# Conditioned transformer block with gated sparse attention, S5 scan and MLP

A Trainium2 kernel in Tile, and a series of changes to it. Each change is traced through the code, then its result is given.

The kernel runs one list of `units`: each loads a weight tile into a `raw` slot; the tile of a GEMM unit is split into `hi` and `lo` parts and feeds three matmuls per block on TensorE, with up to `SPLIT = 2` GEMM units held back in `ready`. Between units, `run_units` steps the generators in `bgs`, which build the S5 branch, prepare the compression, run the scan, load the attention inputs and compute attention, each from its `start` unit to its `end` unit. Large SBUF regions such as `RX`, `RB0` and `RB1` and the PSUM tags `T0`, `T12` and `T3` have one slot each and are handed from phase to phase. Projections go through DRAM scratch such as `d_q`, `d_v` and `d_g` and come back in `attn_setup` and `load_tb`. Tile draws the dependencies and slot releases from the order of the code and places the semaphore waits.

## The inputs

The reference program's inputs, by name, type and shape:

~~~text
x: float32 [1, 256, 2048]
c: float32 [1, 2048]
w_ada: float32 [1, 2048, 12288]
b_ada: float32 [1, 12288]
g_mix: float32 [1, 2048]
w_in: float32 [1, 2048, 11312]
w_ck1: float32 [1, 32, 128, 128]
w_ck2: float32 [1, 128, 128]
pe_ck: float32 [1, 32, 128]
w_cv1: float32 [1, 32, 128, 128]
w_cv2: float32 [1, 128, 128]
pe_cv: float32 [1, 32, 128]
a_re: float32 [1, 128, 64]
a_im: float32 [1, 128, 64]
log_dt: float32 [1, 128]
b_re: float32 [1, 128, 64, 16]
b_im: float32 [1, 128, 64, 16]
c_re: float32 [1, 128, 16, 64]
c_im: float32 [1, 128, 16, 64]
d_skip: float32 [1, 2048]
w_glu: float32 [1, 2048, 2048]
b_glu: float32 [1, 2048]
w_out: float32 [1, 2048, 2048]
g_mlp: float32 [1, 2048]
w_up: float32 [1, 2048, 8192]
w_down: float32 [1, 8192, 2048]
g_final: float32 [2048]
~~~

## The kernel

This version passes the check below. Parts that the changes do not touch are left out, as marked.

~~~python
from contextlib import ExitStack
import numpy as np
import concourse.bass as bass
import concourse.tile as tile
from concourse import mybir
from concourse._compat import with_exitstack
FT = mybir.dt.float32
FR = mybir.dt.float32r
I32 = mybir.dt.int32
AF = mybir.ActivationFunctionType
OP = mybir.AluOpType
AX = mybir.AxisListType
D = 2048
SEQ = 256
DFF = 8192
NH = 16
HD = 128
NG = 4
EPS = 1e-6
MAGIC = 12582912.0
C_Q, C_KC, C_KS, C_VS, C_KW, C_VW, C_GT, C_SSM, C_GA, C_GB = (
    0, 2048, 3072, 3584, 4096, 4608, 5120, 5168, 7216, 9264)
A_SH1, A_SC1, A_GT1, A_SH2, A_SC2, A_GT2 = (i * D for i in range(6))
RAW, HI, LO = 4, 3, 3
SPLIT = 2
ADA2 = [0, 16, 16, 16, 32, 16]
ADA_PE = (0, 1, 2, 3, 4, 5)
SCAN_END = 0.5
ATTN_WAIT = 4
AS0, AS1 = 2, 13
FIN_GAP = 2
LO_FIRST = False
S5_POOL = False
LD0, LD1, P10, P11, P1N, IDLE = 10, 40, 16, 10, 138, 4
KX = 30
IDLE2 = 4
CHUNKS = [(0, 2), (2, 4), (4, 8), (8, 12), (12, 16)]
LEAD, TAIL = 2, 4
PASS = (2, 3, 0, 1)
def constants():
    m = np.zeros((128, 464), np.float32)
    m[:, 0:128] = np.eye(128, dtype=np.float32)
    causal = np.where(np.arange(128)[None, :] <= np.arange(128)[:, None], 0.0, -1e30)
    end = np.arange(16) * 16 + 31
    ok0 = (end[None, :] <= np.arange(128)[:, None]) & (np.arange(16) < 15)[None, :]
    ok1 = (end[None, :] <= 128 + np.arange(128)[:, None]) & (np.arange(16) < 15)[None, :]
    m[:, 128:144] = np.where(ok0, 0.0, -1e30)
    m[:, 144:272] = causal
    m[:, 272:400] = causal
    m[:, 400:416] = np.where(ok1, 0.0, -1e30)
    m[:, 416:432] = ok0
    m[:, 432:448] = ok1
    m[0::32, 448] = 1.0
    m[:, 449] = 1.0
    return m
@with_exitstack
def block_kernel(ctx, tc, cst_in, x, c, w_ada, b_ada, g_mix, w_in, w_ck1, w_ck2, pe_ck,
                 w_cv1, w_cv2, pe_cv, a_re, a_im, log_dt, b_re, b_im, c_re, c_im, d_skip,
                 w_glu, b_glu, w_out, g_mlp, w_up, w_down, g_final, out):
    nc = tc.nc
    V, A, PE = nc.vector, nc.scalar, nc.tensor
    cp = ctx.enter_context(tc.tile_pool(name="const", bufs=1))
    rp = ctx.enter_context(tc.tile_pool(name="regions", bufs=1))
    wp = ctx.enter_context(tc.tile_pool(name="weights", bufs=1))
    sp = ctx.enter_context(tc.tile_pool(name="staging", bufs=1))
    pp_ = ctx.enter_context(tc.tile_pool(name="psum", bufs=1, space=bass.MemoryType.PSUM))
    dp = ctx.enter_context(tc.tile_pool(name="scratch", bufs=1, space=bass.MemoryType.DRAM))
    def bank(tag):
        return pp_.tile([128, 512], FT, tag=tag, name=tag)
    def pair_bank():
        return pp_.tile([128, 2, 512], FT, tag="T12", name="T12")
    def stage():
        return sp.tile([128, 512], FT, tag="st", name="st", bufs=3)
    def big4():
        return sp.tile([128, 1024], FT, tag="s4", name="s4", bufs=2)
    def region(tag, n):
        return rp.tile([128, n], FT, tag=tag, name=tag)
    def scratch(name, shape):
        return dp.tile(shape, FT, tag=name, name=name)
    def fr(ap):
        return ap.bitcast(FR)
    def copy(out, in_, scale=1.0):
        A.activation(out=out, in_=in_, func=AF.Copy, scale=scale)
    def tt(out, a, b, op):
        V.tensor_tensor(out=out, in0=a, in1=b, op=op)
    def ts(out, a, s1, op1, s2=None, op2=None):
        if s2 is None:
            V.tensor_scalar(out=out, in0=a, scalar1=s1, scalar2=None, op0=op1)
        else:
            V.tensor_scalar(out=out, in0=a, scalar1=s1, scalar2=s2, op0=op1, op1=op2)
    def stt(out, a, s, b, op0, op1):
        V.scalar_tensor_tensor(out=out, in0=a, scalar=s, in1=b, op0=op0, op1=op1)
# ... lines 93 to 95 left out
    cst = cp.tile([128, 464], FT, name="cst")
# ... lines 97 to 104 left out
    cols1 = cp.tile([128, 128], FT, name="cols1")
    cols2 = cp.tile([128, 64], FT, name="cols2")
    gmix_c, bada_c = cols1[:, 16:32], cols1[:, 32:128]
    gmlp_c, bglu_c, dskip_c, gfin_c = (cols2[:, 16 * i:16 * i + 16] for i in range(4))
    cond = cp.tile([128, 16], FT, name="cond")
    s1 = cp.tile([128, 16], FT, name="s1")
    sh1 = cp.tile([128, 16], FT, name="sh1")
    ada2 = cp.tile([128, 64], FT, name="ada2")
    gt1_c, sh2_c, sc2_c, gt2_c = (ada2[:, 16 * i:16 * i + 16] for i in range(4))
    s2 = cp.tile([128, 16], FT, name="s2")
    hb = cp.tile([128, 16], FT, name="hb")
    rbc = cp.tile([128, 256], FT, name="rbc")
    lam = cp.tile([128, 2, 64], FT, name="lam")
    l2r = cp.tile([128, 64], FT, name="l2r")
    l2i = cp.tile([128, 2, 64], FT, name="l2i")
    gates = cp.tile([128, 2, 48], FT, name="gates")
    small = cp.tile([128, 8], FT, name="small")
# ... lines 122 to 141 left out
    now = [0]
    def defer(n, fn):
        later.setdefault(now[0] + n, []).append(fn)
    def raw_tile():
        return wp.tile([128, 1024], FT, tag="raw", name="raw", bufs=RAW)
    def hi_tile():
        return wp.tile([128, 1024], FR, tag="hi", name="hi", bufs=HI)
    def lo_tile():
        return wp.tile([128, 1024], FR, tag="lo", name="lo", bufs=LO)
    class Unit:
        def __init__(self, srcs, run, gemm=True, xprep=None, width=1024):
            self.srcs, self.do, self.gemm, self.xprep, self.width = srcs, run, gemm, xprep, width
        def load(self):
            self.raw = raw_tile()
            for view, src in self.srcs:
                nc.sync.dma_start(out=view(self.raw), in_=src)
        def prep(self):
            if self.gemm:
# ... lines 160 to 162 left out
        def prep_lo(self):
            if self.gemm:
                w = self.width
                self.lo = lo_tile()[:, :w]
                tt(self.lo, self.raw[:, :w], self.hi.bitcast(FT), OP.subtract)
            if self.xprep:
                self.xs = self.xprep()
    def run_units(bgs):
        n = len(units)
        for b in bgs:
            b["done"] = 0
        ready = []
        loaded = count = 0
        gemms = np.cumsum([u.gemm for u in units])
        def run_next():
            u = ready.pop(0)
            u.do(u)
        for i, u in enumerate(units):
            now[0] = u.index = i
            while loaded < min(n, i + RAW):
                units[loaded].load()
                loaded += 1
            u.prep()
            if LO_FIRST:
                u.prep_lo()
            if u.gemm:
                ready.append(u)
                if len(ready) > SPLIT:
                    run_next()
            else:
                u.do(u)
            if not LO_FIRST:
                u.prep_lo()
            for fn in later.pop(i, []):
                fn()
            count += u.gemm
            for b in bgs:
                if b["start"] <= i:
                    if b.get("tick"):
                        span, at = b["end"] - b["start"] + 1, i - b["start"] + 1
                    else:
                        b.setdefault("from", count - 1)
                        span, at = max(1, gemms[min(b["end"], n - 1)] - b["from"]), count - b["from"]
                    want = min(b["total"], -(-b["total"] * at // span))
                    while b["done"] < want:
                        b["done"] += 1
                        next(b["gen"], None)
                    if i >= b["end"]:
                        for _ in b["gen"]:
                            pass
        while ready:
            now[0] += 1
            run_next()
        for i in sorted(later):
            for fn in later.pop(i):
                fn()
    def gemm_pass(src, col0, kts, ncol, k_first, k_last, xs, banks, finish, xprep=None, halves=None):
        per = 1024 // ncol
        nb = ncol // 256
        made = {}
        out_units = []
        def src_of(kt0):
            if halves is None:
                if per == 1:
                    return [(lambda r: r, src[kt0 * 128:(kt0 + 1) * 128, col0:col0 + ncol])]
                v = src[kt0 * 128:(kt0 + per) * 128, col0:col0 + ncol].rearrange("(k p) n -> p k n", p=128)
                return [(lambda r: r.rearrange("p (k n) -> p k n", k=per), v)]
            return [((lambda r, j=j: r[:, 512 * j:512 * j + 512]),
                     src[kt0 * 128:(kt0 + 1) * 128, h:h + 512]) for j, h in enumerate(halves)]
        def run(u, kt0):
            if kt0 == kts[0]:
                made["b"] = [bank(t) for t in banks]
            lo = u.lo
            for j in range(ncol // 128):
                o = made["b"][j // 2][:, (j % 2) * 256:(j % 2) * 256 + 256]
                for t in range(per):
                    kt = kt0 + t
                    xh, xl = u.xs if u.xprep else (xs[0][:, kt, :], xs[1][:, kt, :])
                    at = slice(t * ncol + j * 128, t * ncol + j * 128 + 128)
                    first, last = kt == kts[0], kt == kts[-1]
                    PE.matmul(out=o, lhsT=u.hi[:, at], rhs=xh, start=first and j % 2 == 0, stop=False,
                              skip_group_check=True)
                    PE.matmul(out=o, lhsT=u.hi[:, at], rhs=xl, start=False, stop=False, skip_group_check=True)
                    PE.matmul(out=o, lhsT=lo[:, at], rhs=xh, start=False, stop=last, skip_group_check=True)
                if kt0 + per - 1 == kts[-1] and j % 2 == 1:
                    finish(j // 2, made["b"][j // 2])
        for kt0 in kts[::per]:
            units_kt = Unit(src_of(kt0), lambda u, k=kt0: run(u, k),
                            xprep=(lambda k=kt0: xprep(k)) if xprep else None)
            out_units.append(units_kt)
        return out_units
    BA = ["A0", "A1", "A2", "A3"]
# ... lines 255 to 363 left out
    def x_chain(xs, r2):
        tmp_sq = tmp[:, 0:2048]
        dg = stage()
        for t in range(2):
            for k in range(0, 16, 4):
                ps = bank(BA[(k // 4) % 4])
                for j in range(4):
                    PE.transpose(ps[:, j * 128:j * 128 + 128], xs[:, t, (k + j) * 128:(k + j + 1) * 128], ident)
                V.tensor_copy(out=xT[:, k:k + 4, t * 128:t * 128 + 128], in_=ps.rearrange("p (k t) -> p k t", k=4))
                if k == 4:
                    A.activation(out=tmp_sq, in_=xs[:, t, :], func=AF.Square, accum_out=small[:, t:t + 1])
                    yield
            yield
        ts(small[:, 0:2], small[:, 0:2], 1.0 / D, OP.mult, EPS, OP.add)
        rstd(small[:, 2:4], small[:, 0:2], small[:, 4:6])
        for t in range(2):
            ts(dg[:, t * 128:t * 128 + 128], ident, small[:, 2 + t:3 + t], OP.mult)
        yield
        ps = bank("A0")
        for t in range(2):
            PE.matmul(out=ps[:, t * 128:t * 128 + 128], lhsT=ones, rhs=dg[:, t * 128:t * 128 + 128],
                      start=t == 0, stop=True, skip_group_check=True)
        V.tensor_copy(out=rbc, in_=ps[:, 0:256])
        ps = bank("A1")
        PE.transpose(ps[:, 0:64], r2[0:64, :], ident[0:64, 0:64])
        V.tensor_copy(out=cols2, in_=ps[:, 0:64])
        ts(hb, bglu_c, 0.5, OP.mult)
        yield
    def keep_x():
        nc.gpsimd.dma_start(out=d_xT, in_=xT)
        yield
# ... lines 395 to 401 left out
    G = nc.gpsimd if S5_POOL else V
    def gt(out, a, b, op):
        G.tensor_tensor(out=out, in0=a, in1=b, op=op)
# ... lines 405 to 437 left out
    def s5_loads():
        nc.sync.dma_start(out=ldt, in_=log_dt[0].rearrange("(q g) -> q g", g=2))
        nc.sync.dma_start(out=are, in_=a_re[0].rearrange("(q g) p -> q (g p)", g=2))
        nc.sync.dma_start(out=aim, in_=a_im[0].rearrange("(q g) p -> q (g p)", g=2))
        yield
        for i, a in enumerate((c_re, c_im)):
            for g in range(2):
                nc.sync.dma_start(out=rcw[:, i, :, 64 * g:64 * g + 64],
                                    in_=a[0].rearrange("(k g) c p -> (g c) k p", k=16))
                yield
        for i, a in enumerate((b_re, b_im)):
            nc.sync.dma_start(out=rbw[:, i, :], in_=a[0].rearrange("(q g) p c -> q (g p c)", g=2))
            yield
    def s5_prep():
# ... lines 452 to 546 left out
        pb, turn = pair_bank(), [0]
        def half():
            turn[0] += 1
            return pb[:, turn[0] % 2, :]
        ps = half()
        for i, a in enumerate((lr, li, cr, ci, q2r, q2i)):
            PE.transpose(ps[:, 64 * i:64 * i + 64], a, ident[0:64, 0:64])
        yield
        coef = cp.tile([128, 2, 64], FT, tag="t1", name="coef")
# ... lines 556 to 561 left out
        yield
        dm = rs2.rearrange("p (r q n) -> p r q n", r=2, q=64)
        for r_ in range(2):
            for b in range(4):
                ps = half()
                for j in range(4):
                    PE.transpose(ps[:, j * 128:j * 128 + 128], rcw[:, r_, 4 * b + j, :], ident)
                yield
                for g in range(2):
                    o = dm[64 * g:64 * g + 64, r_, 16 * b:16 * b + 16, 16 * g:16 * g + 16]
                    i_ = ps[64 * g:64 * g + 64, :].rearrange("p (q g c) -> p q g c", q=16, g=2)[:, :, g, :]
                    copy(o, i_, scale=1.0 if r_ == 0 else -1.0)
                yield
        nc.gpsimd.dma_start(out=d_c[:, 0:2, :], in_=rs2.rearrange("p (r n) -> p r n", r=2))
        xb = [tmp[:, 1024 * i:1024 * i + 1024].rearrange("p (q c) -> p q c", c=16) for i in range(4)]
        for r_ in range(2):
            for b in range(2):
                ps = half()
                for j in range(8):
                    cc = 8 * b + j
                    PE.transpose(ps[:, 64 * j:64 * j + 64],
                                 rbw[:, r_, :].rearrange("q (n c) -> q n c", c=16)[:, :, cc], ident[0:64, 0:64])
                yield
                V.tensor_copy(out=xb[r_][:, :, 8 * b:8 * b + 8], in_=ps.rearrange("p (c q) -> p q c", c=8))
                yield
        t4 = big4().rearrange("p (q c) -> p q c", c=16)
        def cmul(o, z, w):
# ... lines 589 to 600 left out
        for i in range(2):
            bd = big4()
            nc.gpsimd.memset(bd, 0.0)
            bds.append(bd.rearrange("p (w r n) -> p w r n", w=4, r=2))
        yield
        for _ in range(IDLE):
            yield
        un["k0"] = cp.tile([128, 512], FT, tag="k0", name="k0")
        for pc in range(8):
# ... lines 610 to 632 left out
            yield
            copy(un["k0"][:, 64 * pc:64 * pc + 64], kps[:, 0:64])
            o = rb[pc // 4][:, 1024 * (pc % 4):1024 * (pc % 4) + 1024]
            for wh in range(2):
                ps = half()
                for w in range(2):
                    for r_ in range(2):
# ... lines 640 to 645 left out
        for qh in range(2):
            qs = slice(32 * qh, 32 * qh + 32)
            wr, wi = (lam[:, i, qs].unsqueeze(2).to_broadcast([128, 32, 32]) for i in range(2))
            for i, op in enumerate((OP.add, OP.subtract)):
                gt(em[:, i, qs], dm[:, i, qs], wr, OP.mult)
                yield
                gt(t4b, dm[:, 1 - i, qs], wi, OP.mult)
                yield
                gt(em[:, i, qs], em[:, i, qs], t4b, op)
                yield
        nc.gpsimd.dma_start(out=d_c[:, 2:4, :], in_=tmp.rearrange("p (r n) -> p r n", r=2))
        yield
    def s5_inputs():
        u = un["u"]
        bl = [t.rearrange("p (w r n) -> p w r n", r=2, n=128) for t in rb]
        def load(c4):
            stk = big4().rearrange("p (k w c) -> p k w c", k=4, w=2)
            for w in range(2):
                for h in range(2):
                    for a in range(2):
                        A.dma_start(out=stk[64 * h + 32 * a:64 * h + 32 * a + 32, :, w, :],
                                            in_=u[64 * w + 32 * h:64 * w + 32 * h + 32, 4 * c4:4 * c4 + 4, a, :])
            return stk
        un["stk"] = [load(0), load(1)]
        yield
        def go():
            yield from e_steps(un["stk"], load, u, bl)
        un["E"] = go()
    def e_steps(stks, load, u, bl):
        un["X"] = region("RX", 16384)
        X = un["X"].rearrange("p (c r q) -> p c r q", r=2, q=64)
        un["Xv"] = X
        for c4 in range(4):
            stk = stks[c4]
            for k in range(4):
                if k % 2 == 0:
                    ps = [bank("T0"), bank("T3")]
                else:
                    pb = pair_bank()
                    ps = [pb[:, 0, :], pb[:, 1, :]]
                gw = (4 * c4 + k) * 2
# ... lines 687 to 692 left out
                for w in range(2):
                    for h in range(2):
                        copy(X[:, :, :, 2 * (gw + w) + h].rearrange("p c r -> p r c"),
                             ps[h][:, w * 256:w * 256 + 256].rearrange("p (r c) -> p r c", r=2))
                if k == 3 and c4 < 2:
                    stks.append(load(c4 + 2))
                yield
    def s5_scan():
        X = un["Xv"]
        t1 = cp.tile([128, 2, 64], FT, name="t1", tag="t1", bufs=1)
        t2 = cp.tile([128, 2, 64], FT, name="t2", tag="t2", bufs=1)
        lr = l2r.unsqueeze(1).to_broadcast([128, 2, 64])
        for k in range(1, 128):
            p = X[:, k - 1]
            tt(t1, p, lr, OP.mult)
            tt(t2, p[:, ::-1, :], l2i, OP.mult)
            tt(t1, t1, X[:, k], OP.add)
            tt(X[:, k], t1, t2, OP.add)
            yield
    def s5_outputs():
        cm = []
        for i in range(2):
            rc = region(f"RB{i}", 4096)
            nc.gpsimd.dma_start(out=rc.rearrange("p (r n) -> p r n", r=2), in_=d_c[:, 2 * i:2 * i + 2, :])
            cm.append(rc.rearrange("p (r q n) -> p r q n", r=2, q=64))
        X, u, k0 = un["Xv"], un["u"], un["k0"]
        yield
        yield
        for ct in range(16):
            ps = bank("T0") if ct % 2 == 0 else pair_bank()[:, 0, :]
            for j in range(4):
                b = slice(32 * j, 32 * j + 32)
                PE.matmul(out=ps[b, 0:128], lhsT=k0[b, ct * 32:ct * 32 + 32], rhs=u[b, ct, 0, :],
                          start=True, stop=False, tile_position=(32 * j, 32 * j), skip_group_check=True)
            for r_ in range(2):
                for j in range(4):
                    b = slice(32 * j, 32 * j + 32)
                    PE.matmul(out=ps[b, 1:128], lhsT=cm[1][:, r_, 4 * ct + j, :], rhs=X[:, 0:127, r_, 4 * ct + j],
                              start=False, stop=r_ == 1, tile_position=(0, 32 * j), skip_group_check=True)
            for r_ in range(2):
                for j in range(4):
                    b = slice(32 * j, 32 * j + 32)
                    PE.matmul(out=ps[b, 128:256], lhsT=cm[0][:, r_, 4 * ct + j, :], rhs=X[:, :, r_, 4 * ct + j],
                              start=False, stop=r_ == 1, tile_position=(0, 32 * j), skip_group_check=True)
            st = stage()[:, 0:256]
            uf = u[:, ct].rearrange("p a c -> p (a c)")
            stt(st, uf, dskip_c[:, ct:ct + 1], ps[:, 0:256], OP.mult, OP.add)
            A.activation(out=u[:, ct].rearrange("p a c -> p (a c)").rearrange("p (c a) -> p a c", a=2),
                         in_=st.rearrange("p (a c) -> p a c", a=2), func=AF.Gelu_apprx_tanh)
            yield
        un["ys"] = un["r"].rearrange("p (k t) -> p k t", k=16)
    def vs_units():
        made = {}
# ... lines 746 to 764 left out
    def gate_unit():
        def run(u):
# ... lines 767 to 776 left out
            def fin():
# ... lines 778 to 780 left out
                ts(gates.rearrange("p i n -> p (i n)"), p2[:, 0:96], 0.5, OP.mult, 0.5, OP.add)
            defer(1, fin)
        return [Unit([(lambda r: r[:, 0:768].rearrange("p (k n) -> p k n", n=48),
                       w_in[0, :, C_GT:C_GT + 48].rearrange("(k p) n -> p k n", p=128))], run, width=768)]
# ... lines 785 to 794 left out
    def ada2_units(vec, half, tag):
        off = (A_GT1, A_SH2, A_SC2, A_GT2)[vec] + 1024 * half
        hold = {}
        def run(u, kt):
            if kt == 0:
                hold["a"] = big4()
                ts(hold["a"], u.raw, cond[:, 0:1], OP.mult)
            else:
                stt(hold["a"], u.raw, cond[:, kt:kt + 1], hold["a"], OP.mult, OP.add)
            if kt == 15:
                defer(FIN_GAP, fin1)
        def fin1():
            ps = bank(tag)
            for i in range(2):
                PE.matmul(out=ps[32 * i:32 * i + 32, :], lhsT=ones32, rhs=hold["a"][:, 512 * i:512 * i + 512],
                          start=True, stop=True, tile_position=(0, 32 * i))
            hold["s"] = stage()
            copy(hold["s"][0:64], ps[0:64, :])
            defer(FIN_GAP, fin2)
        def fin2():
            ps = bank(tag)
            for j in range(4):
                PE.transpose(ps[:, 64 * j:64 * j + 64], hold["s"][0:64, 128 * j:128 * j + 128], ident[0:64, 0:64])
            k0 = 16 * vec + 8 * half
            bk = 32 + 16 * vec + 8 * half
            tt(ada2[:, k0:k0 + 8].rearrange("p (h j) -> p h j", h=2),
               ps[:, 0:256].rearrange("p (j h n) -> p h j n", j=4, h=2)[:, :, :, 0],
               bada_c[:, bk:bk + 8].rearrange("p (h j) -> p h j", h=2), OP.add)
            if vec == 2 and half == 1:
                stt(s2, sc2_c, 1.0, gmlp_c, OP.add, OP.mult)
        return [Unit([(lambda r: r, w_ada[0, kt * 128:(kt + 1) * 128, off:off + 1024])],
                     lambda u, k=kt: run(u, k), gemm=False) for kt in range(16)]
    def ada2_pe_units(vec, quarter):
        off = (A_GT1, A_SH2, A_SC2, A_GT2)[vec] + 512 * quarter
        hold = {}
        def run(u, j, half):
            hold[half] = u.raw
            if half == 0:
                return
            if j == 0:
# ... lines 835 to 842 left out
            if j == 3:
                defer(1, fin)
        def fin():
            ps = bank("T3")
# ... lines 847 to 851 left out
            tt(ada2[:, k0:k0 + 4], ada2[:, k0:k0 + 4], bada_c[:, 32 + k0:36 + k0], OP.add)
            if vec == 2 and quarter == 3:
                stt(s2, sc2_c, 1.0, gmlp_c, OP.add, OP.mult)
        return [Unit([(lambda r: r.rearrange("p (k n) -> p k n", k=8),
                       w_ada[0, 1024 * half:1024 * half + 1024, off + 128 * j:off + 128 * j + 128].rearrange(
                           "(k p) n -> p k n", p=128))], lambda u, j=j, half=half: run(u, j, half), gemm=False)
                for j in range(4) for half in range(2)]
    at = {}
    def attn_setup():
        r = region("RX", 16384)
        at["r"] = r
        at["q"] = r[:, 0:4096].rearrange("p (h t) -> p h t", h=16)
        at["v"] = r[:, 4096:6144].rearrange("p (t s n) -> p t s n", t=2, s=2)
        at["K"] = r[:, 6144:8256].rearrange("p (g n) -> p g n", g=4)
        at["m"] = r[:, 8256:12352].rearrange("p (h t) -> p h t", h=16)
        at["free"] = r[:, 12352:16384]
        for i, n in enumerate(("tA", "tB")):
            at[n] = region(f"RB{i}", 4096).rearrange("p (h t) -> p h t", h=16)
        nc.sync.dma_start(out=at["K"][:, :, 0:16], in_=d_kc.rearrange("p (g n) -> p g n", g=4))
        vc = cp.tile([128, 512], FT, tag="k0", name="vc")
        nc.sync.dma_start(out=vc[0:32], in_=d_vc)
        at["vc"] = vc.rearrange("p (g n) -> p g n", g=4)
        for g in range(4):
            hs_ = slice(4 * g, 4 * g + 4)
            nc.sync.dma_start(out=at["q"][:, hs_, :], in_=d_q[:, hs_, :])
            for s in range(2):
                nc.sync.dma_start(
                    out=at["K"][:, g, 16:528].rearrange("p (t s n) -> p t s n", t=2, s=2)[:, :, s, :],
                    in_=d_k[:, 4 * s + g, :].rearrange("p (t n) -> p t n", t=2))
            yield
            nc.sync.dma_start(out=at["v"][:, :, :, 128 * g:128 * g + 128], in_=d_v[:, :, :, 128 * g:128 * g + 128])
            nc.sync.dma_start(out=at["tA"][:, hs_, :], in_=d_g[:, hs_, :])
            yield
            yield
    def load_tb():
        for g in range(4):
            hs_ = slice(4 * g, 4 * g + 4)
            nc.sync.dma_start(out=at["tB"][:, hs_, :], in_=d_g[:, 16 + 4 * g:20 + 4 * g, :])
            yield
    cz = {}
    def compress_setup():
        cz["w2"] = rx[:, 0:256]
        pe = rx[0:64, 256:384]
        nc.gpsimd.dma_start(out=pe[0:32], in_=pe_ck[0])
        nc.gpsimd.dma_start(out=pe[32:64], in_=pe_cv[0])
        nc.gpsimd.dma_start(out=cz["w2"][:, 0:128], in_=w_ck2[0])
        nc.gpsimd.dma_start(out=cz["w2"][:, 128:256], in_=w_cv2[0])
        yield
        ps = bank("T0")
        PE.transpose(ps[:, 0:64], pe, ident[0:64, 0:64])
        pet = rx[:, 384:448]
        V.tensor_copy(out=pet, in_=ps[:, 0:64])
        yield
        mv = rx[:, 4096:7936].rearrange("p (s v o g n) -> p s v o g n", s=2, v=2, o=16, g=4)
        tk = part[2].rearrange("p (k t) -> p k t", k=8)
        for s in range(2):
            for v in range(2):
                pb = pet[:, 32 * s + 16 * v:32 * s + 16 * v + 16]
                for g in range(4):
                    tt(mv[:, s, v, :, g, :].rearrange("p o n -> p n o"),
                       tk[:, 4 * s + g, 16 * v:16 * v + 240].rearrange("p (n l) -> p n l", l=16),
                       pb.unsqueeze(1).to_broadcast([128, 15, 16]), OP.add)
                    if g % 2:
                        yield
        cz["t"] = mv
    def compress_units():
        hold = {}
        res = []
        for l0 in range(0, 32, 8):
            for s, w in enumerate((w_ck1, w_cv1)):
# ... lines 922 to 937 left out
                res.append(Unit([(lambda r: r.rearrange("p (l e) -> p l e", l=8),
                                  w[0, l0:l0 + 8].rearrange("l d e -> d l e"))], run, gemm=False))
        def fin1():
            hid = rx[:, 512:640]
            V.memset(hid, 0.0)
            for i in range(2):
                A.activation(out=hid[64 * i:64 * i + 60, :], in_=hold["ps"][64 * i:64 * i + 60, 0:128],
                             func=AF.Gelu_apprx_tanh)
            hv = rx[:, 768:896].rearrange("p (g n) -> p g n", g=4)
            V.memset(rx[:, 640:960], 0.0)
            defer(1, lambda: fin2(hid, hv))
        def fin2(hid, hv):
            ht = rx[:, 640:768]
            kc = rx[:, 896:960].rearrange("p (g n) -> p g n", g=4)
            ps = bank("T0")
            PE.transpose(ps[:, 0:128], hid, ident)
            V.tensor_copy(out=ht[:, 0:60], in_=ps[:, 0:60])
            V.tensor_copy(out=hv[:, :, 0:15], in_=ps[:, 64:124].rearrange("p (g n) -> p g n", g=4))
            defer(1, lambda: fin3(ht, hv, kc))
        def fin3(ht, hv, kc):
            ps = bank("T0")
            PE.matmul(out=ps[:, 0:60], lhsT=cz["w2"][:, 0:128], rhs=ht[:, 0:60], start=True, stop=True)
            V.tensor_copy(out=kc[:, :, 0:15], in_=ps[:, 0:60].rearrange("p (g n) -> p g n", g=4))
            nc.gpsimd.dma_start(out=d_kc, in_=rx[:, 896:960])
            ps = bank("T3")
            for g in range(4):
                PE.matmul(out=ps[0:32, 128 * g:128 * g + 128], lhsT=hv[:, g, :], rhs=cz["w2"][:, 128:256],
                          start=g == 0, stop=True, skip_group_check=True)
            vc = rx[0:32, 960:1472]
            copy(vc, ps[0:32, :])
            A.dma_start(out=d_vc, in_=vc)
        return res
    def attention():
        fa = at["free"]
        P = [fa[:, 832 * i:832 * i + 832] for i in range(2)]
        PT = [fa[:, 1664:2688]] * 2
        sm = [fa[:, 2688 + 32 * i:2720 + 32 * i] for i in range(2)]
        for i in range(2):
            V.memset(P[i][:, 768:832], 0.0)
        q, K, vv, m = at["q"], at["K"], at["v"], at["m"]
        S = {}
        def scores(h):
            g = h // 4
            S0, S1 = bank("T0"), pair_bank()
            PE.matmul(out=S0[:, 0:272], lhsT=q[:, h, 0:128], rhs=K[:, g, 0:272], start=True, stop=True)
            PE.matmul(out=S1[:, 0, 0:272], lhsT=q[:, h, 128:256], rhs=K[:, g, 0:272], start=True, stop=True)
            PE.matmul(out=S1[:, 1, 16:272], lhsT=q[:, h, 128:256], rhs=K[:, g, 272:528], start=True, stop=True)
            S["s"] = S0, S1
        def exps(h):
            S0, S1 = S["s"]
            p, s_ = P[h % 2], sm[h % 2]
            mx, nm, su, mb = s_[:, 0:6], s_[:, 6:12], s_[:, 12:18], s_[:, 18:20]
            pc = p[:, 768:832].rearrange("p (i n) -> p i n", i=2)
            tt(S0[:, 0:272], S0[:, 0:272], m0, OP.add)
            V.tensor_reduce(out=mx[:, 0:1], in_=S0[:, 0:16], axis=AX.X, op=OP.max)
            V.tensor_reduce(out=mx[:, 1:3], in_=S0[:, 16:272].rearrange("p (s n) -> p s n", s=2), axis=AX.X, op=OP.max)
            tt(S1[:, 0, 0:16], S1[:, 0, 0:16], m1c, OP.add)
            ts(nm[:, 0:3], mx[:, 0:3], -1.0, OP.mult)
            tt(S1[:, 1, 16:272], S1[:, 1, 16:272], m0[:, 16:272], OP.add)
            V.tensor_reduce(out=mx[:, 3:4], in_=S1[:, 0, 0:16], axis=AX.X, op=OP.max)
            V.tensor_reduce(out=mx[:, 4:6], in_=S1[:, :, 16:272].rearrange("p b (s n) -> p s b n", s=2), axis=AX.XY, op=OP.max)
            ts(nm[:, 3:6], mx[:, 3:6], -1.0, OP.mult)
            A.activation(out=pc[:, 0, 0:16], in_=S0[:, 0:16], func=AF.Exp, bias=nm[:, 0:1])
            for s in range(2):
                A.activation(out=p[:, 128 * s:128 * s + 128], in_=S0[:, 16 + 128 * s:144 + 128 * s], func=AF.Exp,
                             bias=nm[:, 1 + s:2 + s], accum_out=su[:, 1 + s:2 + s])
            A.activation(out=pc[:, 1, 0:16], in_=S1[:, 0, 0:16], func=AF.Exp, bias=nm[:, 3:4])
            for s in range(2):
                A.activation(out=p[:, 256 + 256 * s:512 + 256 * s].rearrange("p (b n) -> p b n", b=2),
                             in_=S1[:, :, 16 + 128 * s:144 + 128 * s], func=AF.Exp,
                             bias=nm[:, 4 + s:5 + s], accum_out=su[:, 4 + s:5 + s])
        def weigh(h):
            p, s_ = P[h % 2], sm[h % 2]
            su, cf = s_[:, 12:18], s_[:, 20:26]
            pc = p[:, 768:832].rearrange("p (i n) -> p i n", i=2)
            tt(pc[:, :, 0:16], pc[:, :, 0:16], okm, OP.mult)
            V.tensor_reduce(out=su.rearrange("p (i b) -> p i b", i=2)[:, :, 0], in_=pc[:, :, 0:16], axis=AX.X, op=OP.add)
            ts(su, su, 1e-30, OP.max)
            V.reciprocal(out=cf, in_=su)
            tt(cf.rearrange("p (i b) -> p i b", i=2), cf.rearrange("p (i b) -> p i b", i=2),
               gates[:, :, 3 * h:3 * h + 3], OP.mult)
            for i in range(2):
                ts(pc[:, i, 0:16], pc[:, i, 0:16], cf[:, 3 * i:3 * i + 1], OP.mult)
            for s in range(2):
                A.activation(out=p[:, 128 * s:128 * s + 128], in_=p[:, 128 * s:128 * s + 128], func=AF.Copy,
                             scale=cf[:, 1 + s:2 + s])
                ts(p[:, 256 + 256 * s:512 + 256 * s], p[:, 256 + 256 * s:512 + 256 * s], cf[:, 4 + s:5 + s], OP.mult)
        def turn1(h):
            p, o = P[h % 2], PT[h % 2]
            ps = bank("T3")
            for s in range(2):
                PE.transpose(ps[:, 256 * s:256 * s + 128], p[:, 128 * s:128 * s + 128], ident)
                PE.transpose(ps[:, 256 * s + 128:256 * s + 256], p[:, 256 + 256 * s:384 + 256 * s], ident)
            copy(o[:, 0:512], ps)
        def turn2(h):
            p, o = P[h % 2], PT[h % 2]
            ps = bank("A2")
            for s in range(2):
                PE.transpose(ps[:, 128 * s:128 * s + 128], p[:, 384 + 256 * s:512 + 256 * s], ident)
            for i in range(2):
                PE.transpose(ps[0:32, 256 + 128 * i:384 + 128 * i], p[:, 768 + 32 * i:800 + 32 * i], ident)
            copy(o[:, 512:768], ps[:, 0:256])
            copy(o[0:32, 768:1024], ps[0:32, 256:512])
        def values(h):
            g = h // 4
            o = PT[h % 2]
            ps = bank("A3")
            hd = slice(128 * g, 128 * g + 128)
            PE.matmul(out=ps[:, 0:256], lhsT=vv[:, 0, 0, hd], rhs=o[:, 0:256], start=True, stop=False, skip_group_check=True)
            PE.matmul(out=ps[:, 0:256], lhsT=vv[:, 0, 1, hd], rhs=o[:, 256:512], start=False, stop=False, skip_group_check=True)
            PE.matmul(out=ps[:, 0:256], lhsT=at["vc"][0:32, g, :], rhs=o[0:32, 768:1024], start=False, stop=False, skip_group_check=True)
            PE.matmul(out=ps[:, 128:256], lhsT=vv[:, 1, 0, hd], rhs=o[:, 512:640], start=False, stop=False, skip_group_check=True)
            PE.matmul(out=ps[:, 128:256], lhsT=vv[:, 1, 1, hd], rhs=o[:, 640:768], start=False, stop=True, skip_group_check=True)
            stt(m[:, h, :], at["tA"][:, h, :], 1.0, ps[:, 0:256], OP.add, OP.mult)
        for h in range(NH + 1):
            if h < NH:
                scores(h)
            if h:
                turn1(h - 1)
                turn2(h - 1)
            if h < NH:
                exps(h)
            yield
            if h < NH:
                weigh(h)
            if h:
                values(h - 1)
            yield
    def glu_units():
        res = []
        ry = {}
        def xs_of(kt0):
            if "r" not in ry:
                r = region("RU", 8192)
                ry["r"] = r
                ry["h"] = fr(r[:, 0:4096]).rearrange("p (k t) -> p k t", k=16)
                ry["l"] = fr(r[:, 4096:8192]).rearrange("p (k t) -> p k t", k=16)
                ry["n"] = 0
            while ry["n"] < min(16, kt0 + 2):
                k = ry["n"]
                split(un["ys"][:, k, :], ry["h"][:, k, :], ry["l"][:, k, :])
                ry["n"] += 1
        class View:
            def __init__(self, key):
                self.key = key
            def __getitem__(self, i):
                xs_of(i[1] + 2)
                return ry[self.key][i]
        for g in range(4):
            def finish(b, ps, g=g):
                st = stage()
                ct = g * 4 + 2 * b
                for j in range(2):
                    A.activation(out=st[:, 256 * j:256 * j + 256], in_=ps[:, 256 * j:256 * j + 256], func=AF.Tanh,
                                 scale=0.5, bias=hb[:, ct + j:ct + j + 1])
                ys = un["ys"][:, ct:ct + 2, :].rearrange("p k t -> p (k t)")
                tb = at["tB"][:, ct:ct + 2, :].rearrange("p k t -> p (k t)")
                stt(st, st, 1.0, ys, OP.add, OP.mult)
                stt(tb, tb, 1.0, st, OP.add, OP.mult)
            us = gemm_pass(w_glu[0], 512 * g, list(range(16)), 512, True, True, (View("h"), View("l")), BA[:2], finish)
            res += us
        return res
# ... lines 1100 to 1108 left out
            def xprep(kt, g=g):
                hi, lo = slot(kt % 8)
                m2 = at["m"][:, kt, :]
                if g == 0:
                    stt(m2, at["tB"][:, kt, :], 0.5, m2, OP.mult, OP.add)
                copy(hi, m2, scale=0.5)
                stt(lo, m2, 0.5, hi.bitcast(FT), OP.mult, OP.subtract)
                return hi, lo
# ... lines 1117 to 1141 left out
    def sqrt_table():
        A.activation(out=small[:, 6:7], in_=one, func=AF.Sqrt)
# ... lines 1144 to 1196 left out
            def xprep(kt, g=g):
                hi, lo = slot(kt % 6)
                split(h1["h"][:, kt, :], hi, lo)
                return hi, lo
# ... lines 1201 to 1274 left out
    with tc.manual_schedule():
# ... lines 1276 to 1286 left out
        vs = vs_units()
        units += vs[:4] + weave(vs[4:9], compress_units(), 0)
        marks["E"] = len(units)
        dist = iter(np.cumsum([0] + ADA2))
        def some(a=[next(dist)]):
            lo_, a[0] = a[0], next(dist)
            return e2[lo_:a[0]]
        units += weave(vs[9:] + gate_unit(), some())
        marks["ga"] = len(units)
        units += weave(proj_units(C_GA, d_g, 0, AF.Tanh, 0.5), some())
        marks["q"] = len(units)
        units += weave(proj_units(C_Q, d_q, 0, AF.Copy, HD ** -0.5), some())
        marks["gb"] = len(units)
        units += weave(proj_units(C_GB, d_g, 16, AF.Tanh, 0.5), some())
        marks["glu"] = len(units)
        units += weave(glu_units(), some())
        marks["out"] = len(units)
        units += weave(out_units(), some(), 12)
        marks["up"] = len(units)
        units += weave(up_units(), [u for h in range(2) for u in ada2_units(3, h, "T3")])
        marks["down"] = len(units)
        units += down_units()
        xs, r2 = prelude()
        def at_(name, f, nxt):
            return int(marks[name] + f * (marks[nxt] - marks[name]))
        bgs = [
            dict(name="x", gen=x_chain(xs, r2), start=0, end=6, total=6, tick=True),
            dict(name="xw", gen=keep_x(), start=marks["vs"] - KX, end=marks["vs"] - KX, total=1),
            dict(name="ld", gen=s5_loads(), start=LD0, end=LD1, total=7, tick=True),
            dict(name="p1", gen=s5_prep(), start=P10, end=marks["vs"] - P11, total=P1N + IDLE + IDLE2, tick=True),
            dict(name="cmp", gen=compress_setup(), start=marks["vs"] - 2, end=marks["vs"] + 3, total=12),
            dict(name="stk", gen=s5_inputs(), start=marks["vs"] + 3, end=marks["vs"] + 3, total=1),
            dict(name="in", gen=(x_ for _ in range(1) for x_ in un["E"]), start=marks["E"] + 1, end=marks["ga"] - 1, total=16),
            dict(name="scan", gen=s5_scan(), start=marks["ga"], end=at_("gb", SCAN_END, "glu"), total=128),
            dict(name="outs", gen=s5_outputs(), start=at_("gb", SCAN_END, "glu") + 1, end=marks["glu"] - 1, total=19),
            dict(name="load", gen=attn_setup(), start=marks["glu"] + AS0, end=marks["glu"] + AS1, total=13),
            dict(name="tb", gen=load_tb(), start=marks["glu"] + 12, end=marks["glu"] + 16, total=4),
            dict(name="attn", gen=attention(), start=marks["glu"] + ATTN_WAIT, end=marks["out"] - 2, total=34),
        ]
        run_units(bgs)
_INS = ["x", "c", "w_ada", "b_ada", "g_mix", "w_in", "w_ck1", "w_ck2", "pe_ck", "w_cv1", "w_cv2", "pe_cv",
        "a_re", "a_im", "log_dt", "b_re", "b_im", "c_re", "c_im", "d_skip", "w_glu", "b_glu", "w_out",
        "g_mlp", "w_up", "w_down", "g_final"]
def kernel(**inputs):
    import concourse.bacc as _bacc
# ... lines 1332 to 1338 left out
    args = [nc.dram_tensor(n, a.shape, _mybir.dt.from_np(a.dtype), kind="ExternalInput").ap()
            for n, a in arrays.items()]
    o = nc.dram_tensor("out_0_dram", (1, SEQ, D), FT, kind="ExternalOutput").ap()
# ... lines 1342 to 1346 left out
~~~

## The check

Each version is built for the chip and then run in the instruction-level simulator with its race detector on. The run must end, and the outputs must be finite and agree with the reference within bounds. A version can fail by a data race (a PSUM bank conflict among them), a semaphore race, a deadlock, NaN or inf, wrong values, a read of memory that it has not written, or a refusal by the build. The simulator fills memory that was never written with NaN and refuses most reads of bytes that still belong to an earlier tile. Tile gives a tile its slot at its first write; tiles of one tag take their slots in the order in which the code first writes them, while other ready work may be reordered; a deadlock over slots is found when the kernel is built.

## Change 1, to the kernel above

~~~diff
--- before.py
+++ after.py
@@ -56,7 +56,7 @@
 @with_exitstack
 def block_kernel(ctx, tc, cst_in, x, c, w_ada, b_ada, g_mix, w_in, w_ck1, w_ck2, pe_ck,
                  w_cv1, w_cv2, pe_cv, a_re, a_im, log_dt, b_re, b_im, c_re, c_im, d_skip,
-                 w_glu, b_glu, w_out, g_mlp, w_up, w_down, g_final, out):
+                 w_glu, b_glu, w_out, g_mlp, w_up, w_down, g_final, out, dbg=None):
     nc = tc.nc
     V, A, PE = nc.vector, nc.scalar, nc.tensor
     cp = ctx.enter_context(tc.tile_pool(name="const", bufs=1))
@@ -65,6 +65,9 @@
     sp = ctx.enter_context(tc.tile_pool(name="staging", bufs=1))
     pp_ = ctx.enter_context(tc.tile_pool(name="psum", bufs=1, space=bass.MemoryType.PSUM))
     dp = ctx.enter_context(tc.tile_pool(name="scratch", bufs=1, space=bass.MemoryType.DRAM))
+    def dump(name, ap):
+        if dbg is not None and name in dbg:
+            nc.gpsimd.dma_start(out=dbg[name], in_=ap)
     def bank(tag):
         return pp_.tile([128, 512], FT, tag=tag, name=tag)
     def pair_bank():
@@ -169,6 +172,7 @@
                 self.xs = self.xprep()
     def run_units(bgs):
         n = len(units)
+        log = (dbg or {}).get("log")
         for b in bgs:
             b["done"] = 0
         ready = []
@@ -176,6 +180,8 @@
         gemms = np.cumsum([u.gemm for u in units])
         def run_next():
             u = ready.pop(0)
+            if log:
+                log(u.index, marks)
             u.do(u)
         for i, u in enumerate(units):
             now[0] = u.index = i
@@ -206,16 +212,20 @@
                     want = min(b["total"], -(-b["total"] * at // span))
                     while b["done"] < want:
                         b["done"] += 1
-                        next(b["gen"], None)
+                        if next(b["gen"], b) is b:
+                            b["done"], b["short"] = b["total"], b["done"]
                     if i >= b["end"]:
                         for _ in b["gen"]:
-                            pass
+                            b["over"] = b.get("over", 0) + 1
         while ready:
             now[0] += 1
             run_next()
         for i in sorted(later):
             for fn in later.pop(i):
                 fn()
+        for b in bgs:
+            if log:
+                print("background", b["name"], b["total"], "over", b.get("over"), "short", b.get("short"))
     def gemm_pass(src, col0, kts, ncol, k_first, k_last, xs, banks, finish, xprep=None, halves=None):
         per = 1024 // ncol
         nb = ncol // 256
@@ -656,6 +666,7 @@
         nc.gpsimd.dma_start(out=d_c[:, 2:4, :], in_=tmp.rearrange("p (r n) -> p r n", r=2))
         yield
     def s5_inputs():
+        dump("u", un["r"])
         u = un["u"]
         bl = [t.rearrange("p (w r n) -> p w r n", r=2, n=128) for t in rb]
         def load(c4):
@@ -716,6 +727,7 @@
             nc.gpsimd.dma_start(out=rc.rearrange("p (r n) -> p r n", r=2), in_=d_c[:, 2 * i:2 * i + 2, :])
             cm.append(rc.rearrange("p (r q n) -> p r q n", r=2, q=64))
         X, u, k0 = un["Xv"], un["u"], un["k0"]
+        dump("X", un["X"])
         yield
         yield
         for ct in range(16):
@@ -1055,14 +1067,13 @@
             if h:
                 turn1(h - 1)
                 turn2(h - 1)
-            if h < NH:
-                exps(h)
             yield
             if h < NH:
                 weigh(h)
             if h:
                 values(h - 1)
             yield
+        dump("mA", at["r"][:, 8256:12352])
     def glu_units():
         res = []
         ry = {}
@@ -1319,7 +1330,7 @@
             dict(name="in", gen=(x_ for _ in range(1) for x_ in un["E"]), start=marks["E"] + 1, end=marks["ga"] - 1, total=16),
             dict(name="scan", gen=s5_scan(), start=marks["ga"], end=at_("gb", SCAN_END, "glu"), total=128),
             dict(name="outs", gen=s5_outputs(), start=at_("gb", SCAN_END, "glu") + 1, end=marks["glu"] - 1, total=19),
-            dict(name="load", gen=attn_setup(), start=marks["glu"] + AS0, end=marks["glu"] + AS1, total=13),
+            dict(name="load", gen=attn_setup(), start=marks["glu"], end=marks["glu"] + 11, total=13),
             dict(name="tb", gen=load_tb(), start=marks["glu"] + 12, end=marks["glu"] + 16, total=4),
             dict(name="attn", gen=attention(), start=marks["glu"] + ATTN_WAIT, end=marks["out"] - 2, total=34),
         ]
~~~

The change adds optional debug dumps and logging, records when a background generator ends early or late, takes the `exps(h)` call out of the loop in `attention`, and starts `attn_setup` at `marks["glu"]`. Two things are to be checked: whether `attn_setup` writes `RX`, `RB0` and `RB1` only after the last reads in `s5_outputs`, and whether all that `weigh` and `turn1` read of `P` and `sm` is written beforehand.

`s5_outputs` reads `X` in 16 matmuls per `ct`, 256 in all, with `cm[0]` or `cm[1]` as the other operand. Its entry ends at `marks["glu"] - 1`, where `for _ in b["gen"]:` empties it, one unit ahead of the new start of `attn_setup`. `RX`, `RB0` and `RB1` have one slot each, and a new tile's first write waits for every accessor of the old tile. These writes are ordered.

`attention` clears only `P[i][:, 768:832]`. With the call of `exps(h)` gone, `accum_out` no longer fills `su`. For h = 0, `scores` writes PSUM alone. `weigh` then scales `pc`, and its `V.tensor_reduce` writes columns 0 and 3 of the six in `su`. Next, `ts(su, su, 1e-30, OP.max)` reads all six.

Columns 1, 2, 4 and 5 are columns 15053, 15054, 15056 and 15057 of `at["r"]`, where the last writes were to `X`, the earlier `RX` tile of 16384 columns. The simulator refuses this read. The unwritten `p[:, 0:128]` is met later, because its `A.activation` needs `cf`, computed from `su`.

Verdict: it reads memory that it has not written, or goes out of bounds.

Result: the version read memory that it had not written, or went out of bounds.

~~~text
RuntimeError: Attempt to read data for sbuf tensor RX_8553 (id: 771) accessed memory that's potentially conflicting with
  - RX_3709 (line 80, id: 360)
~~~

## Change 2, to the kernel above

~~~diff
--- before.py
+++ after.py
@@ -879,14 +879,14 @@
                     out=at["K"][:, g, 16:528].rearrange("p (t s n) -> p t s n", t=2, s=2)[:, :, s, :],
                     in_=d_k[:, 4 * s + g, :].rearrange("p (t n) -> p t n", t=2))
             yield
-            nc.sync.dma_start(out=at["v"][:, :, :, 128 * g:128 * g + 128], in_=d_v[:, :, :, 128 * g:128 * g + 128])
-            nc.sync.dma_start(out=at["tA"][:, hs_, :], in_=d_g[:, hs_, :])
+            nc.gpsimd.dma_start(out=at["v"][:, :, :, 128 * g:128 * g + 128], in_=d_v[:, :, :, 128 * g:128 * g + 128])
+            nc.gpsimd.dma_start(out=at["tA"][:, hs_, :], in_=d_g[:, hs_, :])
             yield
             yield
     def load_tb():
         for g in range(4):
             hs_ = slice(4 * g, 4 * g + 4)
-            nc.sync.dma_start(out=at["tB"][:, hs_, :], in_=d_g[:, 16 + 4 * g:20 + 4 * g, :])
+            nc.gpsimd.dma_start(out=at["tB"][:, hs_, :], in_=d_g[:, 16 + 4 * g:20 + 4 * g, :])
             yield
     cz = {}
     def compress_setup():
~~~

The change issues the loads of `at["v"]`, `at["tA"]` and `at["tB"]` from the `nc.gpsimd` queue where `nc.sync` issued them before. Two things are to be checked: whether each load still follows the writes of `d_v` and `d_g` that it reads, and whether the `nc.gpsimd` queue can issue these loads without waiting on work that stands behind them.

`proj_units(C_GA, d_g, 0, AF.Tanh, 0.5)` fills rows 0 to 15 of `d_g` two projections before `marks["glu"]`. `proj_units(C_GB, d_g, 16, AF.Tanh, 0.5)` fills rows 16 to 31 before that mark, save for the `SPLIT = 2` units held back, and `load_tb` starts at `marks["glu"] + 12`. The loads of `d_v` and `d_g` keep their place in the generators. Read-after-write edges follow that place and the DRAM bytes, and the wait goes to whichever queue issues the load. The Trainium skill, "DMA: Bandwidth & Descriptors", says the full count of 16 means all data landed, so each load follows its stores.

With `S5_POOL = False`, `G` is `nc.vector`. The `rc` loads of `s5_outputs` go onto `nc.gpsimd` in that generator's first step, and the generator is emptied at `marks["glu"] - 1`. The moved loads wait for the matmuls that read `X`, `cm[0]` and `cm[1]`. Those matmuls need the two `rc` loads, which stand ahead on the same queue. The queue therefore reaches the moved loads and issues them.

Verdict: it passes the check.

Result: the version passed the check.

## Change 3, to the kernel above

This one passes the check and is taken as given; later changes start from it.

~~~diff
--- before.py
+++ after.py
@@ -56,7 +56,7 @@
 @with_exitstack
 def block_kernel(ctx, tc, cst_in, x, c, w_ada, b_ada, g_mix, w_in, w_ck1, w_ck2, pe_ck,
                  w_cv1, w_cv2, pe_cv, a_re, a_im, log_dt, b_re, b_im, c_re, c_im, d_skip,
-                 w_glu, b_glu, w_out, g_mlp, w_up, w_down, g_final, out):
+                 w_glu, b_glu, w_out, g_mlp, w_up, w_down, g_final, out, dbg=None):
     nc = tc.nc
     V, A, PE = nc.vector, nc.scalar, nc.tensor
     cp = ctx.enter_context(tc.tile_pool(name="const", bufs=1))
@@ -65,6 +65,9 @@
     sp = ctx.enter_context(tc.tile_pool(name="staging", bufs=1))
     pp_ = ctx.enter_context(tc.tile_pool(name="psum", bufs=1, space=bass.MemoryType.PSUM))
     dp = ctx.enter_context(tc.tile_pool(name="scratch", bufs=1, space=bass.MemoryType.DRAM))
+    def dump(name, ap):
+        if dbg is not None and name in dbg:
+            nc.gpsimd.dma_start(out=dbg[name], in_=ap)
     def bank(tag):
         return pp_.tile([128, 512], FT, tag=tag, name=tag)
     def pair_bank():
@@ -169,6 +172,7 @@
                 self.xs = self.xprep()
     def run_units(bgs):
         n = len(units)
+        log = (dbg or {}).get("log")
         for b in bgs:
             b["done"] = 0
         ready = []
@@ -176,6 +180,8 @@
         gemms = np.cumsum([u.gemm for u in units])
         def run_next():
             u = ready.pop(0)
+            if log:
+                log(u.index, marks)
             u.do(u)
         for i, u in enumerate(units):
             now[0] = u.index = i
@@ -206,16 +212,20 @@
                     want = min(b["total"], -(-b["total"] * at // span))
                     while b["done"] < want:
                         b["done"] += 1
-                        next(b["gen"], None)
+                        if next(b["gen"], b) is b:
+                            b["done"], b["short"] = b["total"], b["done"]
                     if i >= b["end"]:
                         for _ in b["gen"]:
-                            pass
+                            b["over"] = b.get("over", 0) + 1
         while ready:
             now[0] += 1
             run_next()
         for i in sorted(later):
             for fn in later.pop(i):
                 fn()
+        for b in bgs:
+            if log:
+                print("background", b["name"], b["total"], "over", b.get("over"), "short", b.get("short"))
     def gemm_pass(src, col0, kts, ncol, k_first, k_last, xs, banks, finish, xprep=None, halves=None):
         per = 1024 // ncol
         nb = ncol // 256
@@ -656,6 +666,7 @@
         nc.gpsimd.dma_start(out=d_c[:, 2:4, :], in_=tmp.rearrange("p (r n) -> p r n", r=2))
         yield
     def s5_inputs():
+        dump("u", un["r"])
         u = un["u"]
         bl = [t.rearrange("p (w r n) -> p w r n", r=2, n=128) for t in rb]
         def load(c4):
@@ -716,6 +727,7 @@
             nc.gpsimd.dma_start(out=rc.rearrange("p (r n) -> p r n", r=2), in_=d_c[:, 2 * i:2 * i + 2, :])
             cm.append(rc.rearrange("p (r q n) -> p r q n", r=2, q=64))
         X, u, k0 = un["Xv"], un["u"], un["k0"]
+        dump("X", un["X"])
         yield
         yield
         for ct in range(16):
@@ -1063,6 +1075,7 @@
             if h:
                 values(h - 1)
             yield
+        dump("mA", at["r"][:, 8256:12352])
     def glu_units():
         res = []
         ry = {}
~~~

## Change 4, on top of change 3

~~~diff
--- before.py
+++ after.py
@@ -24,16 +24,14 @@
 RAW, HI, LO = 4, 3, 3
 SPLIT = 2
 ADA2 = [0, 16, 16, 16, 32, 16]
-ADA_PE = (0, 1, 2, 3, 4, 5)
+ADA_PE = (0, 1)
 SCAN_END = 0.5
 ATTN_WAIT = 4
-AS0, AS1 = 2, 13
-FIN_GAP = 2
 LO_FIRST = False
 S5_POOL = False
 LD0, LD1, P10, P11, P1N, IDLE = 10, 40, 16, 10, 138, 4
 KX = 30
-IDLE2 = 4
+IDLE2 = 2
 CHUNKS = [(0, 2), (2, 4), (4, 8), (8, 12), (12, 16)]
 LEAD, TAIL = 2, 4
 PASS = (2, 3, 0, 1)
@@ -582,11 +580,11 @@
                     i_ = ps[64 * g:64 * g + 64, :].rearrange("p (q g c) -> p q g c", q=16, g=2)[:, :, g, :]
                     copy(o, i_, scale=1.0 if r_ == 0 else -1.0)
                 yield
-        nc.gpsimd.dma_start(out=d_c[:, 0:2, :], in_=rs2.rearrange("p (r n) -> p r n", r=2))
+        A.dma_start(out=d_c[:, 0:2, :], in_=rs2.rearrange("p (r n) -> p r n", r=2))
         xb = [tmp[:, 1024 * i:1024 * i + 1024].rearrange("p (q c) -> p q c", c=16) for i in range(4)]
         for r_ in range(2):
             for b in range(2):
-                ps = half()
+                ps = pair_bank()[:, b, :]
                 for j in range(8):
                     cc = 8 * b + j
                     PE.transpose(ps[:, 64 * j:64 * j + 64],
@@ -814,7 +812,7 @@
             else:
                 stt(hold["a"], u.raw, cond[:, kt:kt + 1], hold["a"], OP.mult, OP.add)
             if kt == 15:
-                defer(FIN_GAP, fin1)
+                defer(1, fin1)
         def fin1():
             ps = bank(tag)
             for i in range(2):
@@ -822,7 +820,7 @@
                           start=True, stop=True, tile_position=(0, 32 * i))
             hold["s"] = stage()
             copy(hold["s"][0:64], ps[0:64, :])
-            defer(FIN_GAP, fin2)
+            defer(1, fin2)
         def fin2():
             ps = bank(tag)
             for j in range(4):
@@ -879,26 +877,26 @@
         at["free"] = r[:, 12352:16384]
         for i, n in enumerate(("tA", "tB")):
             at[n] = region(f"RB{i}", 4096).rearrange("p (h t) -> p h t", h=16)
-        nc.sync.dma_start(out=at["K"][:, :, 0:16], in_=d_kc.rearrange("p (g n) -> p g n", g=4))
+        nc.gpsimd.dma_start(out=at["K"][:, :, 0:16], in_=d_kc.rearrange("p (g n) -> p g n", g=4))
         vc = cp.tile([128, 512], FT, tag="k0", name="vc")
-        nc.sync.dma_start(out=vc[0:32], in_=d_vc)
+        nc.gpsimd.dma_start(out=vc[0:32], in_=d_vc)
         at["vc"] = vc.rearrange("p (g n) -> p g n", g=4)
         for g in range(4):
             hs_ = slice(4 * g, 4 * g + 4)
-            nc.sync.dma_start(out=at["q"][:, hs_, :], in_=d_q[:, hs_, :])
+            nc.gpsimd.dma_start(out=at["q"][:, hs_, :], in_=d_q[:, hs_, :])
             for s in range(2):
-                nc.sync.dma_start(
+                nc.gpsimd.dma_start(
                     out=at["K"][:, g, 16:528].rearrange("p (t s n) -> p t s n", t=2, s=2)[:, :, s, :],
                     in_=d_k[:, 4 * s + g, :].rearrange("p (t n) -> p t n", t=2))
             yield
-            nc.sync.dma_start(out=at["v"][:, :, :, 128 * g:128 * g + 128], in_=d_v[:, :, :, 128 * g:128 * g + 128])
-            nc.sync.dma_start(out=at["tA"][:, hs_, :], in_=d_g[:, hs_, :])
+            nc.gpsimd.dma_start(out=at["v"][:, :, :, 128 * g:128 * g + 128], in_=d_v[:, :, :, 128 * g:128 * g + 128])
+            nc.gpsimd.dma_start(out=at["tA"][:, hs_, :], in_=d_g[:, hs_, :])
             yield
             yield
     def load_tb():
         for g in range(4):
             hs_ = slice(4 * g, 4 * g + 4)
-            nc.sync.dma_start(out=at["tB"][:, hs_, :], in_=d_g[:, 16 + 4 * g:20 + 4 * g, :])
+            nc.gpsimd.dma_start(out=at["tB"][:, hs_, :], in_=d_g[:, 16 + 4 * g:20 + 4 * g, :])
             yield
     cz = {}
     def compress_setup():
@@ -987,18 +985,14 @@
         for i in range(2):
             V.memset(P[i][:, 768:832], 0.0)
         q, K, vv, m = at["q"], at["K"], at["v"], at["m"]
-        S = {}
         def scores(h):
             g = h // 4
+            p, s_ = P[h % 2], sm[h % 2]
+            mx, nm, su, mb = s_[:, 0:6], s_[:, 6:12], s_[:, 12:18], s_[:, 18:20]
             S0, S1 = bank("T0"), pair_bank()
             PE.matmul(out=S0[:, 0:272], lhsT=q[:, h, 0:128], rhs=K[:, g, 0:272], start=True, stop=True)
             PE.matmul(out=S1[:, 0, 0:272], lhsT=q[:, h, 128:256], rhs=K[:, g, 0:272], start=True, stop=True)
             PE.matmul(out=S1[:, 1, 16:272], lhsT=q[:, h, 128:256], rhs=K[:, g, 272:528], start=True, stop=True)
-            S["s"] = S0, S1
-        def exps(h):
-            S0, S1 = S["s"]
-            p, s_ = P[h % 2], sm[h % 2]
-            mx, nm, su, mb = s_[:, 0:6], s_[:, 6:12], s_[:, 12:18], s_[:, 18:20]
             pc = p[:, 768:832].rearrange("p (i n) -> p i n", i=2)
             tt(S0[:, 0:272], S0[:, 0:272], m0, OP.add)
             V.tensor_reduce(out=mx[:, 0:1], in_=S0[:, 0:16], axis=AX.X, op=OP.max)
@@ -1067,8 +1061,6 @@
             if h:
                 turn1(h - 1)
                 turn2(h - 1)
-            if h < NH:
-                exps(h)
             yield
             if h < NH:
                 weigh(h)
@@ -1332,7 +1324,7 @@
             dict(name="in", gen=(x_ for _ in range(1) for x_ in un["E"]), start=marks["E"] + 1, end=marks["ga"] - 1, total=16),
             dict(name="scan", gen=s5_scan(), start=marks["ga"], end=at_("gb", SCAN_END, "glu"), total=128),
             dict(name="outs", gen=s5_outputs(), start=at_("gb", SCAN_END, "glu") + 1, end=marks["glu"] - 1, total=19),
-            dict(name="load", gen=attn_setup(), start=marks["glu"] + AS0, end=marks["glu"] + AS1, total=13),
+            dict(name="load", gen=attn_setup(), start=marks["glu"], end=marks["glu"] + 11, total=13),
             dict(name="tb", gen=load_tb(), start=marks["glu"] + 12, end=marks["glu"] + 16, total=4),
             dict(name="attn", gen=attention(), start=marks["glu"] + ATTN_WAIT, end=marks["out"] - 2, total=34),
         ]
~~~

The change shortens `ADA_PE`, `IDLE2` and the deferrals, moves several DMAs to other queues, draws the `xb` transposes from fresh `pair_bank()` tiles, folds `exps` into `scores`, and starts `attn_setup` earlier. Two things are to be checked: whether the units now built by `ada2_units` get their `s4` and bank slots, and whether `pb` has no use after a later `T12` tile is first written.

At `kt == 0`, `hold["a"] = big4()` takes one of two `s4` slots, and the two matmuls of `fin1`, one unit after `kt == 15`, are its last readers. `fin1` and `fin2` each take `bank(tag)`, read at once by `copy` and by `tt`. The first slice from `some()` is `e2[0:0]`, so these units start no earlier than `marks["ga"]`, and the `in` entry has read the four `stk` tiles by `marks["ga"] - 1`. The slots come free.

`T12` has one slot. `s5_prep` takes `pb` once, and its first transposes through `half()` claim that slot. It is given up only after the last access of `pb`, and `ps = half()` is called again inside `for pc in range(8):`. Now `ps = pair_bank()[:, b, :]` makes a second `T12` tile, whose first write is the `PE.transpose` of `rbw`.

That transpose waits for `pb`, and the remaining uses of `pb` stand behind the transpose in the same generator. The matmuls behind it and the VectorE work behind the `V.tensor_copy` of its result stop too, so four `raw` and three `hi` slots stay held, and the next load and the next `hi` tile wait. The circle is closed.

Verdict: it deadlocks.

Result: the version deadlocked.

~~~text
DeadlockException: Deadlock detected!
Tile T12_1313 (needed by I-1314, InstMatmult from kernel.py::590) is waiting for a slot of tag 'T12' (without tag= or offset=, a tile's tag is its name) of pool 'psum' (bufs=1); all of that tag's slots are held by T12_931.
Tile raw_1330 (needed by I-1331, InstDMACopy from kernel.py::158) is waiting for a slot of tag 'raw' (without tag= or offset=, a tile's tag is its name) of pool 'weights' (bufs=4); all of that tag's slots are held by raw_1233, raw_1269, raw_1280, raw_1322.
Tile hi_1388 (needed by I-1389, InstActivation from kernel.py::84) is waiting for a slot of tag 'hi' (without tag= or offset=, a tile's tag is its name) of pool 'weights' (bufs=3); all of that tag's slots are held by hi_1235, hi_1282, hi_1332.
[cut]
~~~

## Change 5, on top of change 3

~~~diff
--- before.py
+++ after.py
@@ -885,9 +885,9 @@
         at["vc"] = vc.rearrange("p (g n) -> p g n", g=4)
         for g in range(4):
             hs_ = slice(4 * g, 4 * g + 4)
-            nc.sync.dma_start(out=at["q"][:, hs_, :], in_=d_q[:, hs_, :])
+            nc.gpsimd.dma_start(out=at["q"][:, hs_, :], in_=d_q[:, hs_, :])
             for s in range(2):
-                nc.sync.dma_start(
+                nc.gpsimd.dma_start(
                     out=at["K"][:, g, 16:528].rearrange("p (t s n) -> p t s n", t=2, s=2)[:, :, s, :],
                     in_=d_k[:, 4 * s + g, :].rearrange("p (t n) -> p t n", t=2))
             yield
~~~

The change issues the loads of `at["q"]` and of columns 16 to 527 of `at["K"]` from the `nc.gpsimd` queue where `nc.sync` issued them before. Two things are to be checked: whether these writes into `RX` wait for the last reads of `X` in `s5_outputs`, and whether each load follows the writes of `d_q` and `d_k` that it reads.

The matmuls of `s5_outputs` read `X` 16 times per `ct`, 256 times in all, and the generator is emptied at `marks["glu"] - 1`. `attn_setup` starts at `marks["glu"] + AS0`, two units after that mark. `RX` has one slot, and the new tile takes it at the load of `at["K"][:, :, 0:16]`, still on `nc.sync`. The 12 moved loads write columns 0 to 4095 and the 512-column parts of `K` beside those 16 columns. A wait is placed for each issuing queue that has not yet seen the release, so `nc.gpsimd` waits for the last reader of `X` itself. The writes into `RX` follow the reads, and the `rc` loads that those matmuls need stand ahead on the same queue.

`proj_units(C_Q, d_q, 0, AF.Copy, HD ** -0.5)` stands before `marks["gb"]`, and the whole gb section separates it from `marks["glu"]`. The `d_k` loads keep their place in `attn_setup`, so the writes ahead of them in the code stay ahead. Both edges follow the DRAM bytes, and the issuing sequencer waits for the store's full count. `scores` reads `K[:, g, 0:272]` from both queues and waits for both.

Verdict: it passes the check.

Result: the version passed the check.
